# A change to a kernel

A Trainium2 kernel in raw Bass. Each change is traced through the code before it is run; then its result is given, and at the end why.

## The inputs

From the reference program:

~~~python
D_MODEL = 1024
BATCH = 1
SEQ = 256
DEPTH = 1
DEC_BATCH = 1
DEC_SEQ = 2048
PAST_LEN = 256
GRID_W = 64
CONV_DIM = 512
CONV_WIDTH = 31
N_HEADS = 8
QK_NOPE = 64
QK_ROPE = 32
V_DIM = 64
Q_LORA = 256
KV_LORA = 128
N_EXPERTS = 16
EXPERT_FF = 512
EC_FACTOR = 2
ROPE_BASE = 10000.0
Q_BLOCK = 128
EPS = 1e-6
IN_SIZES = (2 * CONV_DIM, Q_LORA, KV_LORA, QK_ROPE, 2 * D_MODEL)
IN_COLS = sum(IN_SIZES)
IN_SPLITS = tuple(int(s) for s in np.cumsum(IN_SIZES)[:-1])
kernel_name = 'hybrid_conformer_mla_ec_moe_diffusion_step'
~~~

The reference program's inputs, by name, type and shape:

~~~text
x_prompt: float32 [1, 256, 1024]
x_sample: float32 [1, 2048, 1024]
cache_ckv: float32 [1, 1, 256, 128]
cache_kpe: float32 [1, 1, 256, 32]
c: float32 [1, 1024]
c_ctx: float32 [1024]
w_ada: float32 [1, 1024, 6144]
b_ada: float32 [1, 6144]
norm1: float32 [1, 1024]
w_in: float32 [1, 1024, 3488]
conv_dw: float32 [1, 31, 512]
conv_dw_b: float32 [1, 512]
conv_ln_g: float32 [1, 512]
conv_ln_b: float32 [1, 512]
w_conv_out: float32 [1, 512, 1024]
q_norm: float32 [1, 256]
w_qb: float32 [1, 256, 768]
kv_norm: float32 [1, 128]
w_kvb: float32 [1, 128, 1024]
w_o_mla: float32 [1, 512, 1024]
w_out: float32 [1, 1024, 1024]
norm2: float32 [1, 1024]
w_router: float32 [1, 1024, 16]
w_e_gate: float32 [1, 16, 1024, 512]
w_e_up: float32 [1, 16, 1024, 512]
w_e_down: float32 [1, 16, 512, 1024]
final_norm: float32 [1024]
~~~

## The kernel

This version passes the check below. Parts that the changes do not touch are left out, as marked.

~~~python
from contextlib import ExitStack
import numpy as np
import concourse.bass as bass
from concourse import mybir
F32 = mybir.dt.float32
F32R = mybir.dt.float32r
BF16 = mybir.dt.bfloat16
U32 = mybir.dt.uint32
ACT = mybir.ActivationFunctionType
ALU = mybir.AluOpType
AX = mybir.AxisListType
P = 128
D = 1024
KD = D // P
S = 2048
PR = 256
T = S + PR
PAST = 256
KEYS = PAST + T
BLK = 512
# ... lines 21 to 27 left out
NOPE, ROPE, DV = 64, 32, 64
HQ = NOPE + ROPE
QL, KVL = 256, 128
E = 16
FF = 512
CAP = 2 * S // E
CAPP = 2 * PR // E
LIST = 64
# ... lines 36 to 51 left out
class Scope:
    def __init__(self, nc, ctx, tag):
        self.nc, self.ctx, self.tag, self.numbers = nc, ctx, tag, []
        ctx.callback(self.zero_sems)
    def sb(self, name, shape, dt=F32):
        return self.ctx.enter_context(self.nc.sbuf_tensor(f"{self.tag}_{name}", shape, dt))
    def ps(self, name, shape):
        return self.ctx.enter_context(self.nc.psum_tensor(f"{self.tag}_{name}", shape, F32))
    def sem(self, name):
        sem = self.ctx.enter_context(self.nc.semaphore(f"{self.tag}_{name}"))
        self.numbers.append(sem.num)
        return sem
# ... lines 64 to 77 left out
def front_phase(nc, t, hT_hi, hT_lo, w_first, ident, silu, kept):
    AU = 16
    NBL = len(BLOCKS)
    PAIRS = T // P // 2
# ... lines 82 to 87 left out
    OUT = FRONT_OUT + [(j, b) for j in range(2, J) if KINDS[j] in "mg" for b in range(NBL)]
# ... lines 89 to 92 left out
    PO = 3
    with ExitStack() as ctx:
# ... lines 95 to 113 left out
        po = p.ps("po", [P, PO, BLK])
# ... lines 115 to 118 left out
        x_ld = [kept.enter_context(nc.semaphore(f"fr_x_ld{k}")) for k in range(4)]
# ... lines 120 to 124 left out
        zero_done, half_a, half_d, turned = (p.sem(n) for n in ("zero_done", "half_a", "half_d", "turned"))
# ... lines 126 to 201 left out
                def squares(q):
                    for u in range(2):
                        i = 2 * q + u
                        act.wait_ge(x_ld[i % 4], 16 * (i // 4) + 16)
                        wait(act, sq_done, i)
                        act.activation(junk, x[:, i % 4], ACT.Square, accum_out=sumsq[:, q % 2, u:u + 1]).then_inc(sq_done, 1)
                    act.wait_ge(ms_done, q + 1)
                    act.activation(root[:, q % 2], meansq[:, q % 2], ACT.Sqrt).then_inc(root_done, 1)
# ... lines 210 to 483 left out
def latents_phase(nc, t, V, ident, raw, room, other, wc_hi, wc_lo):
    NBL = len(BLOCKS)
    RING, PO, SA, SD = 2, 5, 4, 2
    TILES = [n // P for _, n in BLOCKS]
    OUT = []
# ... lines 489 to 510 left out
        sq, diag = p.sb("sq", [P, 3, BLK]), p.sb("diag", [P, 2, BLK])
        turned = p.sb("turned", [P, 2, BLK])
# ... lines 513 to 515 left out
        ones = raw[:, KEYS + T - P:KEYS + T]
# ... lines 517 to 520 left out
        po = p.ps("po", [P, PO, BLK])
# ... lines 522 to 596 left out
                def squares(b):
                    n = BLOCKS[b][1]
                    act.wait_ge(lat_ld[b % RING], 16 * (b // RING) + 16)
                    wait(act, csum_done, b)
                    act.activation(sq[:, :, 0:n], lat[:, b % RING, :, 0:n], ACT.Square).then_inc(sq_done, 1)
# ... lines 602 to 807 left out
def attention_phase(nc, t, V, ident, raw, c_ld, room, other, wc_hi, wc_lo, wo_hi, wo_lo, banks, mixed, norm, eps,
# ... lines 809 to 815 left out
    NW = 4
# ... lines 817 to 857 left out
    with ExitStack() as ctx:
# ... lines 859 to 863 left out
        wraw = p.sb("wraw", [P, D])
        sums, inverse = p.sb("sums", [P, T // P]), p.sb("inverse", [P, T // P])
# ... lines 866 to 868 left out
        part = p.sb("part", [P, 2, 2, BLK])
        ones = p.sb("ones", [P, DV])
# ... lines 871 to 888 left out
        w_ld, w_hi_done, w_lo_done = p.sem("w_ld"), p.sem("w_hi_done"), p.sem("w_lo_done")
# ... lines 890 to 911 left out
        with nc.Block() as block:
# ... lines 913 to 1204 left out
            def _(dve):
# ... lines 1206 to 1223 left out
                    dve.tensor_scalar(q_hi[j // BH % 2][HQ:HQ + 1, tok:tok + n], bank_of(("turn", j))[0:1, 0:n], -1.0, None, ALU.mult
                                      ).then_inc(row_done, 1)
# ... lines 1226 to 1269 left out
                def normed():
# ... lines 1271 to 1323 left out
def mix_phase(nc, t, raw, c_ld, m_ld, wc_hi, wc_lo, wo_hi, wo_lo, w1_hi, w1_lo, banks, mixed, norm, eps,
# ... lines 1325 to 1328 left out
    with ExitStack() as ctx:
# ... lines 1330 to 1346 left out
        mm_done, gated, mix_done = (p.sem(n) for n in ("mm_done", "gated", "mix_done"))
# ... lines 1348 to 1363 left out
        with nc.Block() as block:
# ... lines 1365 to 1461 left out
            def _(act):
# ... lines 1463 to 1468 left out
                def squares(b):
                    n = BLOCKS[b][1]
                    wait(act, var_mm, b - 1)
                    for k in range(CT):
                        act.wait_ge(cent_done, CT * (b - 1) + k + 1)
                        act.activation(sq[:, k, 0:n], c[:, b % 2, k, 0:n], ACT.Square).then_inc(sq_done, 1)
# ... lines 1475 to 1502 left out
            def _(dve):
                def take(i):
# ... lines 1505 to 1536 left out
                def normed(b):
                    n = BLOCKS[b][1]
                    dve.wait_ge(rstd_done, b)
                    dve.wait_ge(sq_done, CT * b)
                    for k in range(CT):
                        dve.scalar_tensor_tensor(out=c[:, b % 2, k, 0:n], in0=c[:, b % 2, k, 0:n], scalar=norm[:, 0, k:k + 1],
                                                 in1=rstd[:, 0:n], op0=ALU.mult, op1=ALU.mult).then_inc(y_done, 1)
# ... lines 1544 to 1591 left out
def out_phase(nc, t, tab, pos, ident, raw, m_ld, w1_hi, w1_lo, gu_ld):
    PAIRS = T // P // 2
    LAST = PAIRS - 1
    QUARTERS, LISTS = 4, P // E
    ROUNDS = 15
    with ExitStack() as ctx:
        p = Scope(nc, ctx, "op")
        affT = p.sb("affT", [E, T])
        wraw = p.sb("wraw", [P, 2, D])
# ... lines 1601 to 1615 left out
        po = p.ps("po", [P, 2, D])
# ... lines 1617 to 1624 left out
        x_ld, x2_st, h_st = p.sems("x_ld", 2), p.sems("x2_st", 2), p.sems("h_st", 2)
        w_hi_done, w_lo_done = p.sem("w_hi_done"), p.sems("w_lo_done", 2)
# ... lines 1627 to 1629 left out
        gain_done, mm_done, gated, x2_done = (p.sem(n) for n in ("gain_done", "mm_done", "gated", "x2_done"))
        sq_done, ms_done, root_done, rstd_done = (p.sem(n) for n in ("sq_done", "ms_done", "root_done", "rstd_done"))
        scaled, h_done, tp_done, hT_done = (p.sem(n) for n in ("scaled", "h_done", "tp_done", "hT_done"))
        quarters_done, lps_done = p.sem("quarters_done"), p.sem("lps_done")
        lg_done, top_done, ex_done, einv_done = (p.sem(n) for n in ("lg_done", "top_done", "ex_done", "einv_done"))
        aff_done, at_done, affT_done = (p.sem(n) for n in ("aff_done", "at_done", "affT_done"))
        k = Scope(nc, ctx, "tk")
        aff4, left = k.sb("aff4", [P, QUARTERS, LIST]), k.sb("left", [P, LIST])
        val, rank = k.sb("val", [P, QUARTERS, LIST]), k.sb("rank", [P, QUARTERS, LIST], U32)
        listed = k.sb("listed", [P, QUARTERS, LIST, 2])
        over = k.sb("over", [P, QUARTERS, LIST])
        topp, atp, atpf = k.sb("topp", [E, CAPP]), k.sb("atp", [E, CAPP], U32), k.sb("atpf", [E, CAPP])
        quarter, four = k.sb("quarter", [E, 4, CAPP]), k.sb("four", [E, 4, CAPP])
        cand, low, kept = k.sb("cand", [P, 3], U32), k.sb("low", [P, 3], U32), k.sb("kept", [P, 1], U32)
# ... lines 1644 to 1664 stand in the diff
        count_done, total_done, kept_done, low_done, cand_done = (
            k.sem(n) for n in ("count_done", "total_done", "kept_done", "low_done", "cand_done"))
        atp_done, turned, tab_done, tail, sums_done, listed_done, list_st = (
            k.sem(n) for n in ("atp_done", "turned", "tab_done", "tail", "sums_done", "listed_done", "list_st"))
        def pipeline(eng, step, loop=True):
            step(0, 0, False, False)
            step(0, 1, True, False)
# ... lines 1672 to 1681 left out
        with nc.Block() as block:
            @block.sync
            def _(sp):
# ... lines 1685 to 1701 left out
                for s in range(2):
                    for dst, at_col in ((shift, 3), (gain, 4)):
                        sp.dma_start(dst[:, s], t["mod"][s, at_col * D:(at_col + 1) * D].partition_broadcast(P)
# ... lines 1705 to 1707 left out
                sp.dma_start(unit[:], t["router_unit"]).then_inc(wr_ld, 16)
# ... lines 1709 to 1733 stand in the diff
                        sp.dma_start(t["h2"][bass.ds(j * P, P), :], h[:, u]).then_inc(h_st[u], 16)
                pipeline(sp, step, loop=False)
                step(LAST // 2, 0, True, True)
                for q in range(2):
                    sp.wait_ge(m_lo_done, PAIRS - 2 + q)
                    sp.dma_start(raw[:, q * 2 * D:(q + 1) * 2 * D].rearrange("p (g k n) -> p g k n", g=2, k=KD),
                                 t["w_gate_up"][q]).then_inc(gu_ld[q], 16)
                sp.wait_ge(listed_done, QUARTERS + 1)
                for q in range(QUARTERS):
                    sp.dma_start(t["ranked"].rearrange("(q p n) c -> q p n c", q=QUARTERS, p=P)[q], listed[:, q]).then_inc(list_st, 16)
                sp.wait_ge(list_st, 16 * QUARTERS)
                for u in range(2):
                    sp.wait_ge(x2_st[u], 16 * PAIRS)
                    sp.wait_ge(h_st[u], 16 * PAIRS)
            @block.scalar
            def _(act):
                def split_m(i, slot, half):
                    act.wait_ge(m_ld[slot], 16 * half + 16)
                    wait(act, mm_done, 2 * i - 2)
                    act.activation(m_hi[:, slot], m_raw[slot], ACT.Copy).then_inc(m_hi_done, 1)
                act.wait_ge(m_ld[0], 16)
                for ks in HALVES:
                    act.activation(m_hi[:, 0, ks], m_raw[0][:, ks], ACT.Copy).then_inc(first_hi, 1)
                for k in range(KD - W1):
                    act.wait_ge(w_ld[k], 16)
                    act.activation(w2_hi[:, k], raw_at[k], ACT.Copy).then_inc(w_hi_done, 1)
# ... lines 1760 to 1766 stand in the diff
                def copy_h(j, i, u):
                    act.wait_ge(tp_done, j + 1)
                    wait(act, quarters_done, i)
                    act.activation(hT[:, u], tp[:].rearrange("p (k n) -> p k n", k=KD), ACT.Copy).then_inc(hT_done, 1)
                def squares(j, i, u):
                    act.wait_ge(x2_done, j + 1)
                    wait(act, tp_done, j - 1)
                    wait(act, h_st[u], 16 * i)
                    act.activation(h[:, u], y[:, u], ACT.Square, accum_out=sumsq[:, u:u + 1]).then_inc(sq_done, 1)
                    act.wait_ge(ms_done, j + 1)
                    act.activation(root[:, u:u + 1], meansq[:, u:u + 1], ACT.Sqrt).then_inc(root_done, 1)
# ... lines 1778 to 1782 left out
                def copy_aff(i):
                    act.wait_ge(at_done, i + 1)
                    act.activation(affT[:, bass.ds(i * 2 * P, 2 * P)], at[:].rearrange("e u n -> e (u n)"), ACT.Copy
                                   ).then_inc(affT_done, 1)
                def step(c, slot, prev, old):
                    i = 2 * c + slot
                    if old:
                        copy_quarters(i - 2)
# ... lines 1791 to 1815 stand in the diff
                copy_aff(LAST)
                act.wait_ge(max_done, QUARTERS * LIST // 8)
                act.activation(listed[:, :, :, 1], val[:], ACT.Copy).then_inc(listed_done, 1)
            @block.gpsimd
            def _(pool):
                for k in range(0, KD - W1, 2):
                    pool.wait_ge(w_hi_done, k + 1)
                    pool.tensor_tensor(w2_lo[:, k], raw_at[k], w2_hi[:, k].bitcast(F32), ALU.subtract).then_inc(w_lo_done[0], 1)
                pool.wait_ge(rows_ld, 16 * 7)
                def shifted(j, u, s):
                    pool.wait_ge(scaled, j + 1)
                    pool.tensor_tensor(h[:, u], h[:, u], shift[:, s], ALU.add).then_inc(h_done, 1)
                def step(c, slot, prev, old):
# ... lines 1829 to 1840 stand in the diff
                def split_m(i, slot):
                    dve.wait_ge(m_hi_done, i)
                    dve.tensor_tensor(m_lo[:, slot], m_raw[slot], m_hi[:, slot].bitcast(F32), ALU.subtract
                                      ).then_inc(m_lo_done, 1)
                for half, ks in enumerate(HALVES):
                    dve.wait_ge(first_hi, half + 1)
                    dve.tensor_tensor(m_lo[:, 0, ks], m_raw[0][:, ks], m_hi[:, 0, ks].bitcast(F32), ALU.subtract).then_inc(first_lo, 1)
                for k in range(1, KD - W1, 2):
                    dve.wait_ge(w_hi_done, k + 1)
                    dve.tensor_tensor(w2_lo[:, k], raw_at[k], w2_hi[:, k].bitcast(F32), ALU.subtract).then_inc(w_lo_done[1], 1)
# ... lines 1851 to 1856 left out
                def gated_sum(j, i, u, s):
                    dve.wait_ge(mm_done, j + 1)
                    wait(dve, x2_st[u], 16 * i)
                    dve.tensor_tensor(y[:, u], po[:, u], gate[:, s], ALU.mult).then_inc(gated, 1)
                    dve.wait_ge(gated, j + 1)
                    dve.wait_ge(x_ld[u], 16 * i + 16)
                    dve.tensor_tensor(y[:, u], y[:, u], x[:, u], ALU.add).then_inc(x2_done, 1)
                def normed(j, u, s):
                    dve.wait_ge(sq_done, j + 1)
                    dve.tensor_scalar(meansq[:, u:u + 1], sumsq[:, u:u + 1], 1.0 / D, EPS, ALU.mult, ALU.add).then_inc(ms_done, 1)
                    dve.wait_ge(root_done, j + 1)
                    dve.reciprocal(rstd[:, u:u + 1], root[:, u:u + 1]).then_inc(rstd_done, 1)
                    dve.wait_ge(rstd_done, j + 1)
                    dve.scalar_tensor_tensor(out=h[:, u], in0=y[:, u], scalar=rstd[:, u:u + 1], in1=gain[:, s],
                                             op0=ALU.mult, op1=ALU.mult).then_inc(scaled, 1)
                def largest(i):
                    dve.wait_ge(lg_done, i + 1)
                    dve.tensor_reduce(top[:], lg, AX.X, ALU.max, negate=True).then_inc(top_done, 1)
                def affinities(i):
                    dve.wait_ge(ex_done, 2 * i + 2)
                    wait(dve, aff_done, 2 * i)
                    dve.reciprocal(einv[:], esum[:]).then_inc(einv_done, 1)
                    dve.wait_ge(einv_done, i + 1)
                    wait(dve, at_done, i)
                    for v in range(2):
                        dve.tensor_scalar(aff[:, v], ex[:, v], einv[:, v:v + 1], None, ALU.mult).then_inc(aff_done, 1)
# ... lines 1883 to 1892 left out
                def sort_round(q, r):
                    if r == 0 and q < QUARTERS - 1:
                        dve.wait_ge(aff_ld[q], 16 * LISTS)
                    rank_round(r, left[:] if r else aff4[:, q], left[:], val[:, q], rank[:, q])
                def step(c, slot, prev, old):
# ... lines 1898 to 1907 left out
                    if i >= 5 and i % 2 == 1:
                        for r in range(half, 2 * half):
                            sort_round(i // 2 - 2, r)
                    gated_sum(2 * i + 1, i, 1, 0)
                    normed(2 * i + 1, 1, 0)
                    if i >= 4 and i % 2 == 0:
                        for r in range(half):
                            sort_round(i // 2 - 2, r)
# ... lines 1916 to 1934 stand in the diff
                    rank_round(r, affT[:, S:T], affT[:, S:T], topp, atp)
                def prompt_lists():
                    dve.wait_ge(at_sorted, sorts[0])
                    dve.tensor_scalar(atpf[:], atp[:], 1.0, float(S), ALU.mult, ALU.add).then_inc(atp_done, 1)
                    dve.wait_ge(max_done, sorts[0])
                    for g in range(4):
                        dve.tensor_scalar(quarter[:, g], atp[:], 4.0, float(4 * S + g), ALU.mult, ALU.add).then_inc(atp_done, 1)
                        dve.tensor_copy(four[:, g], topp[:]).then_inc(atp_done, 1)
                def token_numbers():
                    dve.wait_ge(at_sorted, QUARTERS * LIST // 8)
                    for q in range(QUARTERS):
                        dve.tensor_scalar(listed[:, q, :, 0].bitcast(U32), rank[:, q], group0[:, q:q + 1], None, ALU.add
# ... lines 1947 to 1962 stand in the diff
                    wait(dve, total_done, r)
                    for c in range(3):
# ... lines 1965 to 1986 stand in the diff
                    wait(dve, low_done, r + 1)
                    dve.tensor_scalar(kept[:], digit[:], float(4 ** (ROUNDS - 1 - r)), None, ALU.mult).then_inc(kept_done, 1)
                    dve.wait_ge(kept_done, r + 1)
                    if r + 1 < ROUNDS:
# ... lines 1991 to 1994 left out
                dve.wait_ge(low_done, ROUNDS + 1)
                steps_done = [0]
                def tail_step(*args, op=None, **kw):
                    if steps_done[0]:
# ... lines 1999 to 2038 stand in the diff
                    wait(pe, gated, j - 1)
                    if not isinstance(i, int) or i > 0:
                        pe.wait_ge(m_lo_done, i)
                    for k in range(KD):
                        if isinstance(i, int) and i == 0 and u == 0 and k % 4 == 0:
                            pe.wait_ge(first_lo, k // 4 + 1)
                        if isinstance(i, int) and i == 0 and u == 0 and k >= W1:
                            pe.wait_ge(w_lo_done[(k - W1) % 2], (k - W1) // 2 + 1)
# ... lines 2047 to 2056 left out
                def router(i):
# ... lines 2058 to 2066 left out
                def logits(i):
                    pe.wait_ge(lps_done, i + 1)
                    for v in range(2):
                        mm = pe.matmul(lg[:, v], lps[:, v * P:(v + 1) * P], unit[:], start=True, stop=True, skip_group_check=True)
                    mm.then_inc(lg_done, 1)
                def turn(j, u):
                    pe.wait_ge(h_done, j + 1)
                    wait(pe, hT_done, j)
                    for k in range(KD):
                        mm = pe.transpose(tp[:, k * P:(k + 1) * P], h[:, u, k * P:(k + 1) * P], ident[:])
                    mm.then_inc(tp_done, 1)
                def turn_aff(i):
                    pe.wait_ge(aff_done, 2 * i + 2)
                    wait(pe, affT_done, i)
                    for v in range(2):
                        mm = pe.transpose(at[:, v], aff[:, v], ident[:])
                    mm.then_inc(at_done, 1)
                def step(c, slot, prev, old):
# ... lines 2085 to 2088 left out
                    if prev:
                        turn(2 * i - 2, 0)
                    if old:
                        logits(i - 2)
                    dense(2 * i + 1, i, slot, 1)
                    if prev:
# ... lines 2095 to 2143 stand in the diff
    ORDER = [*range(SAMPLE, TILES), *range(SAMPLE)]
    TOK = CAP + CAPP
    QD = D // 4
    M = FF // P
    SL = ((0, P), (P, P), (CAP, CAPP))
    with ExitStack() as ctx:
# ... lines 2150 to 2163 left out
        py, y3 = p.ps("py", [P, 2, D]), p.ps("y3", [P, QD])
# ... lines 2165 to 2170 left out
        pick_done, pick_s_done, xg_ld, y_st = p.sem("pick_done"), p.sem("pick_s_done"), p.sems("xg_ld", 3), p.sems("y_st", 3)
        tp_done, xhi_done, xlo_done = p.sem("tp_done"), p.sem("xhi_done"), p.sem("xlo_done")
# ... lines 2173 to 2179 stand in the diff
        xq = p.sb("xq", [P, QD])
        sum_l, mean_l, root_l, rstd_l = (p.sb(n, [P, 3]) for n in ("sum_l", "mean_l", "root_l", "rstd_l"))
# ... lines 2182 to 2203 left out
        with nc.Block() as block:
# ... lines 2205 to 2239 left out
            def _(pool):
                def gather(e, u):
                    pool.wait_ge(pick_done, e + 1)
                    pool.sem_inc(may_issue, 1)
                    for i, (_, n) in enumerate(SL):
                        pool.indirect_dma_start(xg[0:n, i], None, t["h2"], bass.IndirectOffsetOnAxis(ap=idx_g[0:n, u, i:i + 1], axis=0)
                                                ).then_inc(xg_ld[i], 16)
# ... lines 2247 to 2266 left out
                def gather_rows():
# ... lines 2268 to 2271 left out
                    pool.sem_inc(may_issue, 1)
                    for i in range(2):
                        pool.indirect_dma_start(xg[:, i], None, t["x2"], bass.IndirectOffsetOnAxis(ap=idx_s[:, 1, i:i + 1], axis=0)
                                                ).then_inc(row_ld[i], 16)
# ... lines 2276 to 2283 stand in the diff
                look_up(3)
                def expert(e, u, first, last):
                    for m in range(M):
                        if m == 0 and not last:
                            pool.wait_ge(tp_done, 6 * e + 6)
                            gather(e + 1, 1 - u)
# ... lines 2290 to 2315 left out
            def _(act):
# ... lines 2317 to 2325 left out
                def squares(n):
                    u = n % U
                    act.wait_ge(fx_ld[u], 16 * (n // U) + 16)
                    wait(act, sq_done, n - 1)
                    wait(act, rstd_done, n - U + 1)
                    act.activation(fsq[:, n % 2], fx[:, u], ACT.Square, accum_out=sumsq[:, u:u + 1]).then_inc(sq_done, 1)
                    act.wait_ge(ms_done, n + 1)
                    act.activation(root[:, u:u + 1], meansq[:, u:u + 1], ACT.Sqrt).then_inc(root_done, 1)
# ... lines 2334 to 2373 left out
            def _(dve):
# ... lines 2375 to 2387 left out
                def x_lo_part(e, i, half, u):
                    at0, n = SL[i]
                    dve.wait_ge(xhi_done, 6 * e + 2 * i + half + 1)
                    part = (slice(None), u, slice(4 * half, 4 * half + 4), slice(at0, at0 + n))
# ... lines 2392 to 2403 left out
                def normed(n):
# ... lines 2405 to 2409 left out
                    dve.reciprocal(rstd[:, u:u + 1], root[:, u:u + 1]).then_inc(rstd_done, 1)
                    dve.wait_ge(rstd_done, n + 1)
# ... lines 2412 to 2417 stand in the diff
                    for half in range(2):
                        x_lo_part(0, i, half, 0)
                def expert(e, u, first, last):
                    for m in range(M):
                        q, slot = M * e + m, m % 2
                        if m == 0 and not last:
# ... lines 2424 to 2475 left out
            def _(pe):
                def turn(e, i, half, u):
                    n = SL[i][1]
                    for k in range(4):
                        at0 = (4 * half + k) * P
                        mm = pe.transpose(turned_in(e, i, half)[:, k * n:(k + 1) * n], xg[0:n, i, at0:at0 + P], ident[0:n, 0:n])
                    mm.then_inc(tp_done, 1)
# ... lines 2483 to 2547 left out
def program(nc, t, upto=99):
    with ExitStack() as ctx:
        ident = ctx.enter_context(nc.sbuf_tensor("identity", [P, P], F32))
        silu = ctx.enter_context(nc.sbuf_tensor("silu", [P, KD, 2], F32))
        tab = ctx.enter_context(nc.sbuf_tensor("tab", [P, E, 4, 2], F32))
        pos = ctx.enter_context(nc.sbuf_tensor("pos", [P, 2, E], U32))
# ... lines 2554 to 2560 left out
        raw = ctx.enter_context(nc.sbuf_tensor("raw", [P, KEYS + T], F32))
        gu_ld = [ctx.enter_context(nc.semaphore(f"gu_ld{k}")) for k in range(2)]
        with ExitStack() as hold:
# ... lines 2564 to 2566 left out
            with ExitStack() as split:
                room = split.enter_context(nc.sbuf_tensor("room", [P, 2 * T + 2 * KEYS], F32R))
# ... lines 2569 to 2571 left out
                V = split.enter_context(nc.sbuf_tensor("V", [P, H, KEYS // P, DV], F32))
                old = V[:].rearrange("p h k d -> p (h k d)")
# ... lines 2574 to 2599 left out
def rotary_constants():
# ... lines 2601 to 2607 left out
    partner = np.where(first, d + half // 2, d - half // 2)
    sign = np.where(first, -1.0, 1.0).astype(np.float32)[:, None]
    return np.tile(np.cos(angle), (4, 1)), np.tile(np.sin(angle) * sign, (4, 1)), partner
def ranking_constants():
# ... lines 2612 to 2623 stand in the diff
    w_ada = i["w_ada"][0].reshape(KD, P, ADA)
# ... lines 2625 to 2636 left out
    for four in range(2):
# ... lines 2638 to 2643 left out
    a = {
# ... lines 2645 to 2653 left out
        "router_unit": np.tile(np.eye(2 * E, E, dtype=np.float32), (4, 1)),
# ... lines 2655 to 2689 left out
~~~

## The check

Each version is built for the chip and then run in the instruction-level simulator with its race detector on. The run must end, and the outputs must be finite and agree with the reference within bounds. A version can fail by a data race, a semaphore race, a deadlock, NaN or inf, wrong values, a read of memory that it has not written, or a refusal by the build. The simulator fills memory that was never written with NaN and refuses most reads of bytes that still belong to an earlier tile.

## Change 1, to the kernel above

~~~diff
--- before.py
+++ after.py
@@ -1644,21 +1644,20 @@
         digit, reach = k.sb("digit", [P, 1]), k.sb("reach", [P, 3])
         bits = k.sb("bits", [P, ROUNDS, 3], U32)
         same, before, ones = k.sb("same", [P, P]), k.sb("before", [P, P]), k.sb("ones", [P, P])
-        same_b = wraw[:, 0, 0:P // 2].bitcast(BF16)
+        same_b, before_b, ones_b = (wraw[:, 0, n * P // 2:(n + 1) * P // 2].bitcast(BF16) for n in range(3))
+        lists = wraw[:, 1, 0:QUARTERS * P]
         group0, slot_of, base = k.sb("group0", [P, QUARTERS]), k.sb("slot", [P, 2]), k.sb("base", [P, 2, E])
-        count, room = k.sb("count", [P, 3], BF16), k.sb("room", [P, 1])
-        n_gt, n_ge, n_eq, cum_eq, take, cum, off = (k.sb(n, [P, QUARTERS]) for n in (
-            "n_gt", "n_ge", "n_eq", "cum_eq", "take", "cum", "off"))
-        diag = x[:, 0, 0:QUARTERS * P].rearrange("p (q n) -> p q n", q=QUARTERS)
+        count = k.sb("count", [P, 3], BF16)
+        n_gt, n_ge, n_eq, take = (k.sb(n, [P, QUARTERS], BF16) for n in ("n_gt", "n_ge", "n_eq", "take"))
+        spare = k.sb("spare", [P, QUARTERS])
         over3 = x[:, 0, 0:3 * QUARTERS * LIST].rearrange("p (c n) -> p c n", c=3)
-        starts = x[:, 0, QUARTERS * P:2 * QUARTERS * P].rearrange("p (e g) -> p e g", e=E)
-        reached, begins = (y[:, u].rearrange("p (i e g) -> p i e g", i=2, e=E) for u in range(2))
-        groups, begun = k.sb("groups", [P, 2, E]), k.sb("begun", [P, 2, E])
+        diag = x[:, 0, 3 * QUARTERS * LIST:].bitcast(BF16).rearrange("p (q n) -> p q n", q=QUARTERS)
+        begins = y[:, 0].rearrange("p (i e g) -> p i e g", i=2, e=E)
+        begun = k.sb("begun", [P, 2, E])
         sums = po[:, 0, 0:E]
-        total, sum_gt = sums[:, 0:3], sums[:, 3:4]
-        eq_before, off_sum = sums[:, 4:4 + QUARTERS], sums[:, 8:8 + QUARTERS]
+        total, ahead, off_sum = sums[:, 0:3], sums[:, 4:4 + QUARTERS], sums[:, 8:8 + QUARTERS]
         tbank = tp[:, 0:3 * E].rearrange("p (v e) -> p v e", v=3)
-        offs = po[:, 0, BLK:BLK + QUARTERS * P]
+        offs, places = po[:, 0, BLK:BLK + QUARTERS * P], x[:, 0, 0:QUARTERS * P]
         aff_ld, aff_pool_ld, const_ld = k.sems("aff_ld", QUARTERS), k.sem("aff_pool_ld"), k.sem("const_ld")
         same_done, max_done, at_sorted, cut_done = k.sem("same_done"), k.sem("max_done"), k.sem("at_sorted"), k.sem("cut_done")
         digit_done = k.sem("digit_done")
@@ -1709,25 +1708,34 @@
                 for dst, src in ((bits, "rank_bits"), (same, "rank_same"), (before, "rank_before"), (group0, "rank_group0"),
                                  (slot_of, "rank_slot"), (base, "rank_base"), (ones, "rank_ones")):
                     sp.dma_start(dst[:], t[src]).then_inc(const_ld, 16)
-                def load_quarter(q, lists):
+                sp.wait_ge(w_lo_done[1], 1)
+                sp.dma_start(lists, t["rank_lists"]).then_inc(const_ld, 16)
+                def load_quarter(q, groups):
                     sp.wait_ge(affT_done, 2 * q + 2)
-                    for g in lists:
+                    load_lists(q, groups)
+                def load_lists(q, groups):
+                    for g in groups:
                         at0 = (LISTS * q + g) * LIST
                         sp.dma_start(aff4[g * E:(g + 1) * E, q], affT[:, at0:at0 + LIST]).then_inc(aff_ld[q], 16)
                 def step(c, slot, prev, old):
                     i = 2 * c + slot
                     if i + 2 < PAIRS:
                         load_m(i + 2, slot)
-                    if i >= 4 and i % 2 == 0:
+                    if i in (4, 6):
                         load_quarter(i // 2 - 2, range(LISTS))
+                    if i == LAST:
+                        sp.wait_ge(affT_done, LAST - 1)
+                        load_lists(QUARTERS - 1, range(LISTS // 2))
+                        sp.wait_ge(affT_done, LAST)
+                        load_lists(QUARTERS - 1, range(LISTS // 2, LISTS, 2))
                     for u in range(2):
                         j = 2 * i + u
-                        if i == LAST and u == 1:
-                            load_quarter(QUARTERS - 1, range(0, LISTS, 2))
                         sp.wait_ge(x2_done, j + 1)
                         sp.dma_start(t["x2"][bass.ds(j * P, P), :], y[:, u]).then_inc(x2_st[u], 16)
                         if i + 1 < PAIRS:
                             load_x(i + 1, u)
+                    if i == LAST - 1:
+                        load_quarter(QUARTERS - 2, range(LISTS))
                     for u in range(2):
                         j = 2 * i + u
                         sp.wait_ge(h_done, j + 1)
@@ -1760,7 +1768,8 @@
                 split_m(1, 1, 0)
                 act.wait_ge(const_ld, 16 * 7)
                 act.wait_ge(w_lo_done[0], 1)
-                act.activation(same_b, same[:], ACT.Copy).then_inc(same_done, 1)
+                for dst, src in ((same_b, same[:]), (before_b, before[:]), (ones_b, ones[:])):
+                    act.activation(dst, src, ACT.Copy).then_inc(same_done, 1)
                 def copy_quarters(i):
                     act.wait_ge(quarters_done, i + 1)
                     act.activation(lps[:], quarters, ACT.Copy).then_inc(lps_done, 1)
@@ -1791,25 +1800,25 @@
                     for u in range(2):
                         if prev:
                             copy_h(2 * i - 2 + u, i - 1, u)
+                        if old and u == 1:
+                            copy_aff(i - 2)
                         squares(2 * i + u, i, u)
                         if old and u == 0:
                             exponentials(i - 2)
                         if u == 0 and prev:
                             split_m(i + 1, 1 - slot, c + slot)
-                    if old:
-                        copy_aff(i - 2)
                 pipeline(act, step)
                 copy_quarters(LAST - 2)
                 copy_h(2 * LAST - 2, LAST - 1, 0)
-                squares(2 * LAST, LAST, 0)
                 exponentials(LAST - 2)
                 copy_h(2 * LAST - 1, LAST - 1, 1)
                 copy_aff(LAST - 2)
                 copy_quarters(LAST - 1)
                 exponentials(LAST - 1)
                 copy_aff(LAST - 1)
+                squares(2 * LAST, LAST, 0)
+                copy_h(2 * LAST, LAST, 0)
                 squares(2 * LAST + 1, LAST, 1)
-                copy_h(2 * LAST, LAST, 0)
                 copy_h(2 * LAST + 1, LAST, 1)
                 copy_quarters(LAST)
                 exponentials(LAST)
@@ -1829,12 +1838,12 @@
                     for u in range(2):
                         shifted(2 * (2 * c + slot) + u, u, 0)
                 pipeline(pool, step)
-                shifted(2 * LAST, 0, 1)
                 pool.wait_ge(affT_done, LAST)
                 q = QUARTERS - 1
-                for g in range(1, LISTS, 2):
+                for g in range(LISTS // 2 + 1, LISTS, 2):
                     at0 = (LISTS * q + g) * LIST
                     pool.dma_start(aff4[g * E:(g + 1) * E, q], affT[:, at0:at0 + LIST]).then_inc(aff_pool_ld, 16)
+                shifted(2 * LAST, 0, 1)
                 shifted(2 * LAST + 1, 1, 1)
             @block.vector
             def _(dve):
@@ -1916,19 +1925,22 @@
                 pipeline(dve, step, loop=False)
                 dve.memset(tab[:], 0.0).then_inc(tab_done, 1)
                 dve.memset(low[:].bitcast(F32), 0.0).then_inc(low_done, 1)
-                dve.memset(cum_eq[:], 0.0).then_inc(tab_done, 1)
-                dve.memset(cum[:], 0.0).then_inc(tab_done, 1)
-                gated_sum(2 * LAST, LAST, 0, 1)
-                largest(LAST - 2)
-                normed(2 * LAST, 0, 1)
-                affinities(LAST - 2)
-                dve.wait_ge(const_ld, 16 * 7)
+                dve.wait_ge(const_ld, 16 * 8)
                 dve.tensor_copy(cand[:], bits[:, 0]).then_inc(cand_done, 1)
                 for r in range(2):
                     sort_round(QUARTERS - 2, r)
+                largest(LAST - 2)
+                for r in range(2, 4):
+                    sort_round(QUARTERS - 2, r)
+                affinities(LAST - 2)
+                for r in range(4, 6):
+                    sort_round(QUARTERS - 2, r)
                 largest(LAST - 1)
                 affinities(LAST - 1)
-                gated_sum(2 * LAST + 1, LAST, 1, 1)
+                gated_sum(2 * LAST, LAST, 0, 1)
+                for r in range(6, LIST // 8):
+                    sort_round(QUARTERS - 2, r)
+                normed(2 * LAST, 0, 1)
                 def prompt_round(r):
                     if r == 0:
                         dve.wait_ge(affT_done, PAIRS)
@@ -1947,16 +1959,21 @@
                                           ).then_inc(listed_done, 1)
                 def tab_prompt():
                     dve.wait_ge(turned, 1)
-                    dve.wait_ge(tab_done, 3)
+                    dve.wait_ge(tab_done, 1)
                     dve.tensor_copy(tab[0:CAPP, :, 2, 0].bitcast(U32), tbank[0:CAPP, 0]).then_inc(tab_done, 1)
                     dve.tensor_copy(tab[:, :, 2, 1], tbank[:, 1]).then_inc(tab_done, 1)
                     dve.tensor_copy(tab[:, :, 3, 0].bitcast(U32), tbank[:, 2]).then_inc(tab_done, 1)
-                left_over = [lambda r=r: sort_round(QUARTERS - 2, r) for r in range(2, LIST // 8)]
-                left_over += [lambda r=r: sort_round(QUARTERS - 1, r) for r in range(LIST // 8)]
-                left_over.append(token_numbers)
-                prompt = {7: (0,), 8: (1, 2), 9: (3,)}
-                dve.wait_ge(aff_ld[QUARTERS - 1], 8 * LISTS)
-                dve.wait_ge(aff_pool_ld, 8 * LISTS)
+                beside = {r: [lambda n=n: sort_round(QUARTERS - 1, n) for n in ns]
+                          for r, ns in {0: (0, 1), 1: (2,), 4: (3, 4), 5: (5,), 6: (6,), 7: (7,)}.items()}
+                beside[2] = [lambda: gated_sum(2 * LAST + 1, LAST, 1, 1)]
+                beside[3] = [lambda: normed(2 * LAST + 1, 1, 1)]
+                beside[7].insert(0, lambda: largest(LAST))
+                beside[8] = [lambda: affinities(LAST), token_numbers]
+                for n in range(CAPP // 8):
+                    beside[10 + n] = [lambda n=n: prompt_round(n)]
+                beside[14] = [prompt_lists]
+                dve.wait_ge(aff_ld[QUARTERS - 1], 16 * (LISTS - LISTS // 4))
+                dve.wait_ge(aff_pool_ld, 16 * (LISTS // 4))
                 dve.wait_ge(x2_done, 2 * LAST + 1)
                 for r in range(ROUNDS):
                     dve.wait_ge(cand_done, r + 1)
@@ -1965,22 +1982,8 @@
                         dve.tensor_scalar(over3[:, c], aff4[:].rearrange("p q n -> p (q n)"),
                                           cand[:, c:c + 1].bitcast(F32), None, ALU.is_ge, ALU.add, accum_out=count[:, c:c + 1]
                                           ).then_inc(count_done, 1)
-                    if r == 0:
-                        normed(2 * LAST + 1, 1, 1)
-                    if r == 4:
-                        largest(LAST)
-                    if r == 5:
-                        affinities(LAST)
-                    for n in prompt.get(r, ()):
-                        prompt_round(n)
-                    if r == 10:
-                        prompt_lists()
-                    if r == 13:
-                        tab_prompt()
-                    if r not in prompt:
-                        for work in left_over[0:2]:
-                            work()
-                        del left_over[0:2]
+                    for work in beside.get(r, ()):
+                        work()
                     dve.wait_ge(total_done, r + 1)
                     dve.tensor_scalar(reach[:], total, float(CAP), None, ALU.is_ge, ALU.add, accum_out=digit[:]).then_inc(digit_done, 1)
                     dve.wait_ge(digit_done, r + 1)
@@ -1999,40 +2002,29 @@
                         dve.wait_ge(tail, steps_done[0])
                     op(*args, **kw).then_inc(tail, 1)
                     steps_done[0] += 1
-                def cumulate(dst, src):
-                    tail_step(dst[:, 1:2], src[:, 0:1], op=dve.tensor_copy)
-                    for q in range(2, QUARTERS):
-                        tail_step(dst[:, q:q + 1], dst[:, q - 1:q], src[:, q - 1:q], ALU.add, op=dve.tensor_tensor)
                 dve.wait_ge(count_done, 3 * ROUNDS)
                 for n, compare in ((n_gt, ALU.is_gt), (n_ge, ALU.is_ge)):
                     tail_step(over[:], aff4[:], low[:, 0:1].bitcast(F32), None, compare, op=dve.tensor_scalar)
-                    tail_step(n[:], over[:], AX.X, ALU.add, op=dve.tensor_reduce)
+                    with nc.allow_low_precision(reason="whole numbers up to 64 are exact in bfloat16"):
+                        tail_step(n[:], over[:], AX.X, ALU.add, op=dve.tensor_reduce)
                 tail_step(n_eq[:], n_ge[:], n_gt[:], ALU.subtract, op=dve.tensor_tensor)
-                cumulate(cum_eq, n_eq)
+                tab_prompt()
                 dve.wait_ge(sums_done, 1)
-                tail_step(room[:], sum_gt, -1.0, float(CAP), ALU.mult, ALU.add, op=dve.tensor_scalar)
-                tail_step(take[:], eq_before, -1.0, room[:], ALU.mult, ALU.add, op=dve.tensor_scalar)
-                tail_step(out=take[:], in0=take[:], scalar=0.0, in1=n_eq[:], op0=ALU.max, op1=ALU.min, op=dve.scalar_tensor_tensor)
-                tail_step(take[:], take[:], n_gt[:], ALU.add, op=dve.tensor_tensor)
-                cumulate(cum, take)
+                tail_step(spare[:], ahead, -1.0, float(CAP), ALU.mult, ALU.add, op=dve.tensor_scalar)
+                tail_step(out=spare[:], in0=spare[:], scalar=0.0, in1=n_eq[:], op0=ALU.max, op1=ALU.min, op=dve.scalar_tensor_tensor)
+                tail_step(take[:], spare[:], n_gt[:], ALU.add, op=dve.tensor_tensor)
                 dve.wait_ge(sums_done, 2)
-                tail_step(off[:], off_sum, op=dve.tensor_copy)
-                dve.wait_ge(x2_done, 2 * PAIRS)
-                for q in range(QUARTERS):
-                    tail_step(diag[:, q], ident[:], off[:, q:q + 1], None, ALU.mult, op=dve.tensor_scalar)
+                tail_step(diag, ident[:].unsqueeze(1).to_broadcast([P, QUARTERS, P]),
+                          off_sum.unsqueeze(2).to_broadcast([P, QUARTERS, P]), ALU.mult, op=dve.tensor_tensor)
                 dve.wait_ge(sums_done, 3)
-                for u in range(2):
-                    dve.wait_ge(x2_st[u], 16 * PAIRS)
-                tail_step(starts, offs.rearrange("p (g e) -> p e g", e=E), op=dve.tensor_copy)
+                tail_step(places, lists, offs, ALU.add, op=dve.tensor_tensor)
+                dve.wait_ge(x2_st[0], 16 * PAIRS)
                 for i in range(2):
-                    tail_step(reached[:, i], starts, slot_of[:, i:i + 1], None, ALU.is_le, op=dve.tensor_scalar)
-                    tail_step(out=begins[:, i], in0=starts, scalar=slot_of[:, i:i + 1], in1=starts, op0=ALU.is_le, op1=ALU.mult,
+                    tail_step(out=begins[:, i], in0=offs.rearrange("p (g e) -> p e g", e=E), scalar=slot_of[:, i:i + 1],
+                              in1=places.rearrange("p (g e) -> p e g", e=E), op0=ALU.is_ge, op1=ALU.mult,
                               op=dve.scalar_tensor_tensor)
-                tail_step(groups[:], reached, AX.X, ALU.add, op=dve.tensor_reduce)
                 tail_step(begun[:], begins, AX.X, ALU.max, op=dve.tensor_reduce)
-                tail_step(out=groups[:], in0=groups[:], scalar=float(E * LIST), in1=base[:], op0=ALU.mult, op1=ALU.add,
-                          op=dve.scalar_tensor_tensor)
-                tail_step(pos[:], groups[:], begun[:], ALU.subtract, op=dve.tensor_tensor)
+                tail_step(pos[:], begun[:], base[:], ALU.add, op=dve.tensor_tensor)
             @block.tensor
             def _(pe):
                 def dense(j, i, slot, u, between=()):
@@ -2095,49 +2087,57 @@
                         turn(2 * i - 1, 1)
                     if old:
                         turn_aff(i - 2)
-                pipeline(pe, step)
-                dense(2 * LAST, LAST, 0, 0)
-                router(LAST - 2)
-                turn(2 * LAST - 2, 0)
-                logits(LAST - 2)
-                dense(2 * LAST + 1, LAST, 0, 1,
-                      ((1, lambda: turn(2 * LAST - 1, 1)), (3, lambda: turn_aff(LAST - 2)), (4, lambda: router(LAST - 1)),
-                       (6, lambda: logits(LAST - 1))))
-                turn_aff(LAST - 1)
-                turn(2 * LAST, 0)
-                pe.wait_ge(same_done, 1)
-                pe.wait_ge(gated, 2 * LAST + 1)
-                for r in range(ROUNDS):
-                    if r == 2:
-                        turn(2 * LAST + 1, 1)
-                    if r == 3:
-                        router(LAST)
-                    if r == 4:
-                        logits(LAST)
-                    if r == 6:
-                        turn_aff(LAST)
-                    if r == 12:
-                        pe.wait_ge(hT_done, 2 * PAIRS)
-                        pe.wait_ge(atp_done, 9)
-                        pe.transpose(tbank[0:CAPP, 0], atpf[:], ident[0:E, 0:E])
-                        pe.transpose(tbank[:, 1], four[:].rearrange("e g n -> e (g n)"), ident[0:E, 0:E])
-                        pe.transpose(tbank[:, 2], quarter[:].rearrange("e g n -> e (g n)"), ident[0:E, 0:E]).then_inc(turned, 1)
+                def turn_tables():
+                    pe.wait_ge(hT_done, 2 * PAIRS)
+                    pe.wait_ge(atp_done, 9)
+                    pe.transpose(tbank[0:CAPP, 0], atpf[:], ident[0:E, 0:E])
+                    pe.transpose(tbank[:, 1], four[:].rearrange("e g n -> e (g n)"), ident[0:E, 0:E])
+                    pe.transpose(tbank[:, 2], quarter[:].rearrange("e g n -> e (g n)"), ident[0:E, 0:E]).then_inc(turned, 1)
+                def totals(r):
                     pe.wait_ge(count_done, 3 * r + 3)
                     wait(pe, digit_done, r)
                     pe.matmul(total, same_b, count[:], start=True, stop=True, skip_group_check=True).then_inc(total_done, 1)
+                def running(out, part, last):
+                    mm = pe.matmul(out, before_b, part[:], start=True, stop=False, skip_group_check=True)
+                    for d in range(1, QUARTERS):
+                        mm = pe.matmul(out[:, d:], same_b, part[:, 0:QUARTERS - d], start=False, stop=last and d == QUARTERS - 1,
+                                       skip_group_check=True)
+                    return mm
+                pipeline(pe, step)
+                dense(2 * LAST, LAST, 0, 0,
+                      ((1, lambda: router(LAST - 2)), (2, lambda: turn(2 * LAST - 2, 0)), (3, lambda: logits(LAST - 2)),
+                       (4, lambda: turn(2 * LAST - 1, 1)), (5, lambda: turn_aff(LAST - 2)), (5, lambda: router(LAST - 1)),
+                       (6, lambda: logits(LAST - 1))))
+                pe.wait_ge(same_done, 3)
+                def first_total():
+                    pe.wait_ge(gated, 2 * LAST + 1)
+                    totals(0)
+                dense(2 * LAST + 1, LAST, 0, 1, ((0, lambda: turn_aff(LAST - 1)), (5, first_total)))
+                for r in range(1, ROUNDS):
+                    if r == 2:
+                        turn(2 * LAST, 0)
+                    if r == 5:
+                        turn(2 * LAST + 1, 1)
+                    if r == 6:
+                        router(LAST)
+                    if r == 7:
+                        logits(LAST)
+                    if r == 9:
+                        turn_aff(LAST)
+                    totals(r)
                 pe.wait_ge(digit_done, ROUNDS)
-                pe.wait_ge(tab_done, 3)
+                turn_tables()
+                pe.wait_ge(gated, 2 * PAIRS)
+                pe.wait_ge(tail, 5)
+                running(ahead, n_eq, False)
+                for q in range(QUARTERS):
+                    mm = pe.matmul(ahead, same_b, n_gt[:, q:q + 1].to_broadcast([P, QUARTERS]), start=False,
+                                   stop=(q == QUARTERS - 1), skip_group_check=True)
+                mm.then_inc(sums_done, 1)
                 pe.wait_ge(tail, 8)
-                for q in range(QUARTERS):
-                    pe.matmul(sum_gt, same[:], n_gt[:, q:q + 1], start=(q == 0), stop=(q == QUARTERS - 1), skip_group_check=True)
-                pe.matmul(eq_before, before[:], n_eq[:], start=True, stop=False, skip_group_check=True)
-                pe.matmul(eq_before, same[:], cum_eq[:], start=False, stop=True, skip_group_check=True).then_inc(sums_done, 1)
-                pe.wait_ge(tail, 15)
-                pe.matmul(off_sum, before[:], take[:], start=True, stop=False, skip_group_check=True)
-                pe.matmul(off_sum, same[:], cum[:], start=False, stop=True, skip_group_check=True).then_inc(sums_done, 1)
-                pe.wait_ge(tail, 20)
-                pe.wait_ge(gated, 2 * PAIRS)
-                pe.matmul(offs, ones[:], diag.rearrange("p q n -> p (q n)"), start=True, stop=True).then_inc(sums_done, 1)
+                running(off_sum, take, True).then_inc(sums_done, 1)
+                pe.wait_ge(tail, 9)
+                pe.matmul(offs, ones_b, diag.rearrange("p q n -> p (q n)"), start=True, stop=True).then_inc(sums_done, 1)
 def moe_phase(nc, t, tab, pos, ident, raw, gu_ld):
     U, SAMPLE, TILES = 9, S // P, T // P
     BEFORE, LATE, LATER = 4, 9, 13
@@ -2173,7 +2173,7 @@
         g_mm, u_mm, d_mm = p.sem("g_mm"), p.sem("u_mm"), p.sem("d_mm")
         silu_done, hid_done, hhi_done, hlo_done, y_done = (
             p.sem(n) for n in ("silu_done", "hid_done", "hhi_done", "hlo_done", "y_done"))
-        may_issue = p.sem("may_issue")
+        may_issue, looked = p.sem("may_issue"), p.sem("looked")
         fx, fsq = p.sb("fx", [P, U, D]), p.sb("fsq", [P, 2, D])
         norm, norm3, qsame = p.sb("norm", [P, D]), p.sb("norm3", [P, QD]), p.sb("qsame", [P, P])
         sumsq, meansq, root, rstd = (p.sb(n, [P, U]) for n in ("sumsq", "meansq", "root", "rstd"))
@@ -2276,8 +2276,9 @@
                     pool.indirect_dma_start(xq[:], None, t["x2"].rearrange("t (g n) -> (t g) n", g=4),
                                             bass.IndirectOffsetOnAxis(ap=idx_s[:, 1, 3:4], axis=0)).then_inc(row_ld[2], 16)
                 look_up(0)
+                pool.sem_inc(looked, 1)
+                gather(0, 0)
                 look_up(1)
-                gather(0, 0)
                 pool.wait_ge(glo_done, 1)
                 split_gu(1, 1)
                 look_up(2)
@@ -2412,6 +2413,7 @@
                     dve.scalar_tensor_tensor(out=fx[:, u], in0=fx[:, u], scalar=rstd[:, u:u + 1], in1=norm[:],
                                              op0=ALU.mult, op1=ALU.mult).then_inc(f_done, 1)
                 dve.wait_ge(ghi_done, 1)
+                dve.wait_ge(looked, 1)
                 dve.tensor_tensor(gu_lo[:, 0], raw_gu[:, 0], gu_hi[:, 0].bitcast(F32), ALU.subtract).then_inc(glo_done, 1)
                 pick(0, 0)
                 for i in range(3):
@@ -2612,12 +2614,13 @@
     group, expert = np.divmod(np.arange(P), E)
     same = expert[:, None] == expert[None, :]
     slot = np.arange(P)[:, None] + np.array([0, P])[None, :]
-    base = slot[:, :, None] + LIST * np.arange(E)[None, None, :] - E * LIST
+    base = slot[:, :, None] + LIST * np.arange(E)[None, None, :]
+    lists = np.tile(np.repeat(np.arange(S // LIST) * E * LIST, E), (P, 1))
     f = np.float32
     return {"rank_bits": np.tile((np.arange(1, 4)[None, :] << np.arange(28, -1, -2)[:, None]).astype(np.uint32), (P, 1, 1)),
             "rank_same": same.astype(f), "rank_before": (same & (group[:, None] < group[None, :])).astype(f),
-            "rank_group0": (group[:, None] * LIST + np.arange(0, S, P // E * LIST)[None, :]).astype(f), "rank_slot": slot.astype(f),
-            "rank_base": base.astype(f), "rank_ones": np.ones((P, P), f),
+            "rank_group0": (group[:, None] * LIST + np.arange(0, S, P // E * LIST)[None, :]).astype(f), "rank_slot": -slot.astype(f),
+            "rank_base": base.astype(f), "rank_ones": -np.ones((P, P), f), "rank_lists": lists.astype(f),
             "quarter_same": (np.arange(P)[:, None] % CAPP == np.arange(P)[None, :] % CAPP).astype(f)}
 def laid_out(i):
     w_in = i["w_in"][0].reshape(KD, P, -1)
~~~

### Trace

1. The diff in order.
- Scope: `same_b, before_b, ones_b` in `wraw[:, 0, 0:192]`, `lists` in `wraw[:, 1, 0:512]`, `diag` in bf16 at `x[:, 0, 768:]`, `ahead`, `spare`, `places`, and bf16 counts.
- sync: an eighth DMA on `const_ld`, behind `w_lo_done[1]`. Quarter loads move, with `aff_ld[3]` taking 6 DMAs.
- scalar: three `same_done` copies, `copy_aff` moved, tail reordered.
- gpsimd: lists 5 and 7 on `aff_pool_ld`.
- vector: `const_ld` wait 128, the `beside` table, `tab_done` 1, new tail.
- tensor: `dense` with `between`, `first_total`, `running`, `turn_tables`.
- moe: `looked`, with `gather(0, 0)` earlier.
- Host: base, lists, negated slot and negated ones.

2. Sizes. `over3` takes 3·4·64 = 768 words of `x[:, 0]`. The other 256 words give 512 bf16 = 4·128, so `diag` fits beside it. `places` covers words 0:512, written after the last `over3` count. `ahead` and `off_sum` lie in bank 0 of `po`, `offs` in bank 1. No overlap among live values here.

3. Does the moved `copy_aff(i - 2)` close a cycle? For i = 7 it waits `at_done` 6, from `turn_aff(5)`, which follows `dense(15)` and `turn(13)`. `dense(15)` needs `gated` 14. `turn_aff(5)` needs `affinities(5)`. Vector's step shows `gated_sum(2 * i + 1...)`, `normed` and sorting up to its end, and `pipeline` follows at once, so the affinities call stands in the omitted lines before them. It does not depend on `squares(15)`. No cycle there.

4. Quarter loads. PAIRS = 9, LAST = 8, LISTS = 8. Sync at i = 4, 6, 7 waits `affT_done` 2, 4, 6. At i = 8 it waits 7 for lists 0..3, columns 1536..1791 (block 6), then 8 for lists 4 and 6; gpsimd takes 5 and 7. The counts are 16·6 and 16·2, as vector waits. Every list has an owner.

5. Tail between engines. Tensor's `dense(16)` runs `router(6)`, `turn(14)`, `logits(6)`, `turn(15)`, `turn_aff(6)`, `router(7)`, `logits(7)`. `turn(15)` needs `hT_done` 15, and scalar's `copy_h(14)` needs `quarters_done` 7, from `router(6)`. `dense(17)` needs `gated` 16, already given, and starts with `turn_aff(7)`. Then `copy_aff(7)` gives `affT_done` 8, the last quarter arrives, and vector can count for `first_total` at k = 5. `normed(16)` needs `squares(16)`, which follows `copy_aff(7)`; that is reachable. How `between` handles two entries at 5 is in an omitted line.

6. Rounds. `beside[2]` runs `gated_sum(17)`, and `dense(17)` ends before round 1. `squares(17)` follows `copy_h(16)`, fed by `turn(16)` before `totals(2)`. `turn(17)` at 5 follows `normed(17)` at 3. `logits(8)` before `totals(7)` serves `largest(8)` in `beside[7]`. `turn_aff(8)` at 9 follows `affinities(8)` at 8, and prompt rounds 10..13 wait `affT_done` 9. The order holds.

7. Tail counts. Steps 1 to 5 end with `n_eq`; tensor waits 5. Steps 6, 7, 8 end with `take`; tensor waits 8. `diag` is 9; tensor waits 9. `running` adds `same` times part shifted by d = 1..3, which is the old cumulation. Whole numbers to 64 in the counts and to 256 in the offsets are exact in bf16. `ones_b` is -1, so `offs` = -off; `offs >= -slot` is off ≤ slot, and the maximum of G·1024 - off plus `base` equals the old formula. `scalar_tensor_tensor` has one PSUM input, which the Trainium skill's PSUM page allows. The values agree.

8. `wraw` reuse. Scalar writes `wraw[:, 0]` after `w_lo_done[0]` 1, while sync writes `wraw[:, 1]` after `w_lo_done[1]` 1. Where `raw_at[0]` and `raw_at[1]` lie is left out; the two waits match chunks 0 and 1 in order. The printed lines show no clash.

9. `const_ld`. Sync issues seven DMAs in the loop, the seventh being `ones`, each `.then_inc(const_ld, 16)`, and then `sp.wait_ge(w_lo_done[1], 1)` and `sp.dma_start(lists, ...).then_inc(const_ld, 16)`. Vector waits `16 * 8`, the whole total. Scalar keeps `act.wait_ge(const_ld, 16 * 7)`, after which it copies `same`, `before` and `ones`. Can the eighth DMA be in flight at that wait? It needs vector's subtraction for k = 1, which needs `w_hi_done` 2. Scalar makes that increment in its weight loop, ahead of the `const_ld` wait. Nothing links the eighth issue to that wait having passed, nor makes sync wait for the first seven.

10. Numbers for that wait. Suppose six loads have given 96, the `ones` load 8 of its 16 and the `lists` load 8: the sum is 112 and scalar passes with half of `ones` missing. Does the common queue exclude it? The Trainium skill's DMA page says completion is not FIFO per issuing engine, each SDMA engine posting its own +1, and that two DMAs in flight on one semaphore can fill one another's count. So the value 112 no longer identifies the first seven loads. `w_lo_done[1]` orders the buffer reuse only; it gives no order for completion. Before the change 112 was the whole total, so the wait was exact.

11. The moe change. Gpsimd raises `looked` after `look_up(0)`, and vector waits for 1 before `glo_done`. `gather(0, 0)` waits on `pick_done` from vector, which no longer needs anything from gpsimd by then in the printed lines. This place shows no cycle.

12. Weighing. Arithmetic, tail counts and the cross-engine order hold. The fault is scalar's wait at 112 on a semaphore that eight unordered loads now raise to 128. It comes early in the phase, and a detector can flag it even if the loads happen to land in order. The forecast is a semaphore race on `const_ld`; the remaining doubt is whether the detector treats loads of one queue as ordered.

Verdict before the run: it fails with a semaphore race (chance of passing: 27 in 100).

### Result

The version failed with a semaphore race.

~~~text
SemaphoreRace: Activation (I-21759) waits for semaphore $182 tk_const_ld >= 112, which can be met by SP (I-21579) (incremented it to 16), SP (I-21580) (incremented it to 32), SP (I-21581) (incremented it to 48), SP (I-21582) (incremented it to 64), SP (I-21583) (incremented it to 80), SP (I-21584) (incremented it to 96), SP (I-21585) (incremented it to 112) and also by SP (I-21580) (incremented it to 32), SP (I-21581) (incremented it to 48), SP (I-21582) (incremented it to 64), SP (I-21583) (incremented it to 80), SP (I-21584) (incremented it to 96), SP (I-21585) (incremented it to 112), SP (I-21587) (incremented it to 128): on hardware the wait may pass after either.
~~~

## Trying a fix

Step 9 of the trace found this fault, and step 10 its mechanism. The message's wait on `tk_const_ld >= 112` is scalar's `16 * 7`; I-21579 to I-21585 are the seven loads of the loop, and I-21587, reaching 128, is `lists`. The wait must count all eight, as vector's does.

~~~diff
--- before.py
+++ after.py
@@ -1767,5 +1767,5 @@
                     act.activation(w2_hi[:, k], raw_at[k], ACT.Copy).then_inc(w_hi_done, 1)
                 split_m(1, 1, 0)
-                act.wait_ge(const_ld, 16 * 7)
+                act.wait_ge(const_ld, 16 * 8)
                 act.wait_ge(w_lo_done[0], 1)
                 for dst, src in ((same_b, same[:]), (before_b, before[:]), (ones_b, ones[:])):
~~~

At 128 every increment of `const_ld` is counted, so none is left to stand in for another. Scalar now also waits for the `lists` load, hence for vector's subtraction at k = 1. That needs only `first_hi` and `w_hi_done` 2, both raised earlier by scalar, so no cycle shows. Other shared counters, `aff_ld` and `aff_pool_ld`, are awaited at full totals. The doubt left is a fault the early stop hid: reuse of `wraw` under omitted `raw_at` lines, or the new tail. Chance of passing: 80 in 100.

The patched version passed the check.

The run confirms that the check passes with scalar waiting for all eight loads; the patched version was not run on a chip. The patch cures the fault but adds more order than needed: scalar copies `same`, `before` and `ones`, never `lists`, yet now waits for that load. "The wait must count all eight" is too strong: a separate semaphore for `lists`, awaited by vector before `places`, would keep `16 * 7` exact, with vector's wait on `const_ld` then also at `16 * 7`. Alternatively, sync could wait for 112 before it issues `lists`, and scalar's wait at `16 * 7` would be safe on the shared semaphore.

## Why change 1 failed

The deciding rule, from the message and the Trainium skill's DMA page, is that loads in flight together on one semaphore can fill each other's count, since completion is not FIFO per issuing engine. The increments of the `lists` load were ordered neither after scalar's wait nor after the increments that this wait counted; either order would have made the wait safe. Before the change only the seven loads raised `const_ld`, so scalar's threshold was the whole total. By the skill page a chip could be harmed too: scalar could copy part of `same`, `before` or `ones` before it lands. That harm was not run.

The trace in hindsight. The forecast was right, by the right cause; steps 9 and 10 decided it. Step 10 splits the count over partial loads, while the message prints a variant with one whole load replaced. Step 3 placed the affinities call in omitted lines, and step 8 left the position of `raw_at` open. Step 12's doubt whether loads of one queue count as ordered is settled for this wait: the checker does not order these loads' increments of `const_ld`. The patched version keeps the rest of the change and passes, so the simulator finds no fault in the new tail, the `between` order or `looked`; this settles nothing about the chip.

To carry over. When a change adds a DMA to a semaphore that already has waits, check every older wait: a threshold that was the full total is now a partial one. It races if the new load's increments are ordered neither after that wait nor after the increments it counts, and issuing all the loads from one queue does not give that order.
